# A change to a kernel

A Trainium2 kernel in Tile. Each change is traced through the code before it is run; then its result is given, and at the end why.

## The inputs

From the reference program:

~~~python
D_MODEL = 1024
BATCH = 1
SEQ = 1024
DEPTH = 1
PLE_DIM = 256
ATTN_HEADS = 8
ATTN_KV_HEADS = 2
ATTN_HEAD_DIM = 64
ATTN_GROUPS = ATTN_HEADS // ATTN_KV_HEADS
WINDOW = 128
ATTN_BLOCK = 128
ROPE_THETA = 10000.0
DN_HEADS = 4
DN_HEAD_DIM = 128
DN_CONV = 4
DN_CHUNK = 64
D_FF = 4 * D_MODEL
EPS = 1e-6
ATTN_Q = ATTN_HEADS * ATTN_HEAD_DIM
ATTN_KV = ATTN_KV_HEADS * ATTN_HEAD_DIM
DN_W = DN_HEADS * DN_HEAD_DIM
MIX_WIDTH = ATTN_Q + DN_W
SPLIT_SIZES = (ATTN_Q, ATTN_KV, ATTN_KV, DN_W, DN_W, DN_W, DN_W, DN_HEADS, DN_HEADS)
D_IN = sum(SPLIT_SIZES)
CONV_CH = 3 * DN_W
kernel_name = "hybrid_swa_sink_gated_deltanet_block"
_drawn_inputs = setup_inputs
def setup_inputs(seed: int = 0) -> dict:
    key = jax.random.key(seed)
    ks = jax.random.split(key, 20)
    f32 = jnp.float32
    nrm = lambda k, shape, s: jax.random.normal(k, shape, f32) * s
    gain = lambda k, shape: 1.0 + 0.02 * jax.random.normal(k, shape, f32)
    dt = jnp.exp(jax.random.uniform(ks[6], (DEPTH, DN_HEADS), f32, np.log(1e-3), np.log(1e-1)))
    return {
        "x": nrm(ks[0], (BATCH, SEQ, D_MODEL), 1.0),
        "p": nrm(ks[1], (DEPTH, BATCH, SEQ, PLE_DIM), 1.0),
        "norm_mix": gain(ks[2], (DEPTH, D_MODEL)),
        "w_in": nrm(ks[3], (DEPTH, D_MODEL, D_IN), D_MODEL ** -0.5),
        "conv_w": nrm(ks[4], (DEPTH, DN_CONV, CONV_CH), DN_CONV ** -0.5),
        "a_log": jnp.log(jax.random.uniform(ks[5], (DEPTH, DN_HEADS), f32, 1.0, 16.0)),
        "dt_bias": dt + jnp.log(-jnp.expm1(-dt)),
        "dn_norm": gain(ks[7], (DEPTH, DN_HEAD_DIM)),
        "sinks": nrm(ks[8], (DEPTH, ATTN_HEADS), 0.5),
        "w_o": nrm(ks[9], (DEPTH, MIX_WIDTH, D_MODEL), MIX_WIDTH ** -0.5),
        "norm_mlp": gain(ks[10], (DEPTH, D_MODEL)),
        "w_up": nrm(ks[11], (DEPTH, D_MODEL, D_FF), D_MODEL ** -0.5),
        "w_down": nrm(ks[12], (DEPTH, D_FF, D_MODEL), D_FF ** -0.5),
        "norm_ple": gain(ks[13], (DEPTH, D_MODEL)),
        "w_ple_gate": nrm(ks[14], (DEPTH, D_MODEL, D_MODEL), D_MODEL ** -0.5),
        "w_ple_proj": nrm(ks[15], (DEPTH, PLE_DIM, D_MODEL), PLE_DIM ** -0.5),
        "norm_final": gain(ks[16], (D_MODEL,)),
    }
def setup_inputs(seed=0):
    import zlib
    import numpy as np
    out = dict(_drawn_inputs(seed))
    spreads = {}
    factors = {'norm_mix': 4.063,
     'dn_norm': 6.792,
     'sinks': 200.0,
     'norm_mlp': 11.824,
     'norm_ple': 200.0,
     'norm_final': 23.547,
     'p': 8.0,
     'w_ple_gate': 8.0,
     'w_ple_proj': 8.0}
    for name, (base, spread) in spreads.items():
        noise = np.random.default_rng([zlib.crc32(name.encode()), seed]).standard_normal(out[name].shape)
        drawn = base * np.exp(spread * noise) if base else spread * noise
        out[name] = __import__('jax').numpy.asarray(drawn.astype(out[name].dtype))
    for name, factor in factors.items():
        out[name] = (out[name] * factor).astype(out[name].dtype)
    return out
~~~

## The kernel

This version passes the check below. Parts that the changes do not touch are left out, as marked.

~~~python
from contextlib import ExitStack
import numpy as np
import concourse.bass as bass
import concourse.tile as tile
from concourse import bacc, mybir
from concourse.bass_utils import run_bass_kernel_spmd
from concourse._compat import with_exitstack
F32 = mybir.dt.float32
F32R = mybir.dt.float32r
AF = mybir.ActivationFunctionType
ALU = mybir.AluOpType
AX = mybir.AxisListType
PSUM = bass.MemoryType.PSUM
DRAM = bass.MemoryType.DRAM
P = 128
D = 1024
S = 1024
NT = 8
KT = 8
HB = 512
FF = 4096
EPS = 1e-6
# ... lines 23 to 29 stand in the diff
    shape[dim] = n
    return a.to_broadcast(shape)
@with_exitstack
def hybrid_block(ctx, tc, t, out, dbg=None):
    nc = tc.nc
    V, A, G, T, SY = nc.vector, nc.scalar, nc.gpsimd, nc.tensor, nc.sync
    cnt = [0]
    def nm(s):
        cnt[0] += 1
        return f"{s}{cnt[0]}"
    def pool(name, bufs=1, **k):
        return ctx.enter_context(tc.tile_pool(name=name, bufs=bufs, **k))
    cp = pool("cp")
    wraw = pool("wraw", bufs=2)
    wsp = pool("wsp", bufs=4)
    keep = pool("keep")
    cvp = pool("cvp", bufs=2)
    dram = pool("dram", space=DRAM)
    psg = pool("psg", bufs=4, space=PSUM)
    psd = pool("psd", bufs=3, space=PSUM)
    pse = pool("pse", bufs=1, space=PSUM)
    def bank(p=psg):
        return p.tile([P, 512], F32, tag="b", name=nm("bk"))
    def ctile(shape, name, dt=F32):
        return cp.tile(shape, dt, tag=name, name=name)
    R1 = keep.tile([P, 8192], F32R, tag="R1", name="R1")
    H = keep.tile([P, 8228], F32, tag="H", name="H")
    AT = keep.tile([P, 4096], F32, tag="AT", name="AT")
    con = ctile([P, K_END], "con")
    ident = con[:, K_ID:K_ID + P]
    mle = con[:, K_LE:K_LE + P]
    mgt = con[:, K_GT:K_GT + P]
    ones = ctile([P, P], "ones")
    V.memset(ones, 1.0)
# ... lines 64 to 69 left out
    mgtR = ctile([P, P], "mgtR", F32R)
    rows = ctile([P, 144], "rows")
    A.dma_start(rows, t["rows"].partition_broadcast(P))
    A.dma_start(con, t["con"])
# ... lines 74 to 82 left out
    zero = cvp.tile([P, HB], F32, tag="cv", name="zero")
    G.memset(zero, 0.0)
    for x in XD:
        G.dma_start(x.rearrange("y (a b) -> (y a) b", a=2), zero)
    def split(hi, lo, src, lo_eng, src_for_hi=None):
        A.copy(hi, src)
        lo_eng.tensor_tensor(lo, src, hi.bitcast(F32), op=ALU.subtract)
    def wunit(src, n=512, lo_eng=None, sp=None, rp=None):
        raw = (rp or wraw).tile([P, 512], F32, tag="raw", name=nm("raw"))
        SY.dma_start(raw[:, :n], src)
        w = (sp or wsp).tile([P, 2, 512], F32R, tag="w", name=nm("w"))
# ... lines 94 to 96 left out
    def mm3(o, lh, rh, first, last):
        for i, (a, b) in enumerate(PASSES):
            T.matmul(o, lh(a), rh(b), start=first and i == 0, stop=last and i == 2)
    def uview(u, b, kt):
        o = (b * KT + kt) * HB
        return u[:, o:o + HB]
    def gemm_b(srcs, u, evac, lo_eng=None):
        bs = [bank() for _ in range(4)]
# ... lines 105 to 111 left out
    def gemm_a(srcs, u, evac, n=512, lo_eng=None, step=None, mid=None):
        bs = [bank() for _ in range(4)]
# ... lines 114 to 124 left out
    def wcol(c0, n=512):
        return lambda kt: t["w_in"][kt * P:(kt + 1) * P, c0:c0 + n]
    rsb = ctile([P, HB], "rsb")
    def slot(n):
        return AT[:, n * HB:(n + 1) * HB]
    def u_step(hb, u, eng):
        def step(kt):
            xr = slot(4 + (kt + 2) % 3 + 1 if kt else 4) if hb else slot(kt)
            acc = slot(4 * hb)
            SY.dma_start(xr, t["xT"][kt * P:(kt + 1) * P, hb * HB:(hb + 1) * HB])
            g = gmix[:, kt:kt + 1]
            A.activation(uview(u, 0, kt), xr, AF.Copy, scale=g)
            V.scalar_tensor_tensor(uview(u, 1, kt), xr, g, uview(u, 0, kt).bitcast(F32),
                                   op0=ALU.mult, op1=ALU.subtract)
            A.activation(xr, xr, AF.Square)
            if kt:
                eng.tensor_tensor(acc, acc, xr, op=ALU.add)
        return step
    def u_rstd(hb, xp):
        acc = slot(4 * hb)
        b = bank(psd)
        for tt in range(4):
            T.matmul(b[:, tt:tt + 1], acc[:, tt * P:(tt + 1) * P], ones[:, 0:1],
                     start=True, stop=True)
        ms = xp.tile([P, 4], F32, tag="ms", name=nm("ms"), bufs=2)
        V.tensor_scalar(ms, b[:, 0:4], 1.0 / D, EPS, op0=ALU.mult, op1=ALU.add)
        r = rstd[:, hb * 4:hb * 4 + 4]
        G.tensor_tensor(r, ms, mhalf[:, 0:4], op=ALU.pow)
    def rows_rstd(hb):
        dg = cvp.tile([P, 4, P], F32, tag="cv", name=nm("dg"))
        for tt in range(4):
            V.tensor_scalar(dg[:, tt], ident, rstd[:, hb * 4 + tt:hb * 4 + tt + 1], None,
                            op0=ALU.mult)
        b = bank(psd)
        for tt in range(4):
            T.matmul(b[:, tt * P:(tt + 1) * P], ones, dg[:, tt], start=True, stop=True)
        A.copy(rsb, b)
    def rs(tt):
        return rstd[:, tt:tt + 1]
    def conv_evac(kind, hb, dst, cvp):
        def evac(m, b):
            j = kind * 4 + m
            x = dst[:, m]
            G.tensor_copy(x[:, 0:3], halo[:, j])
            V.tensor_tensor(x[:, 3:3 + HB], b, rsb, op=ALU.mult)
            if hb == 0:
                G.tensor_copy(halo[:, j], x[:, HB:HB + 3])
            cv = cvp.tile([P, HB], F32, tag="cv", name=nm("cv"))
            A.activation(cv, x[:, 0:HB], AF.Copy, scale=cw[:, j, 0:1])
            for i in range(1, 4):
                V.scalar_tensor_tensor(cv if i < 3 else x[:, 3:], x[:, i:i + HB], cw[:, j, i:i + 1],
                                       cv, op0=ALU.mult, op1=ALU.add)
# ... lines 177 to 181 left out
    XW = 4 * (HB + 3)
    k0, v0, q0 = (h4(H[:, i * XW:(i + 1) * XW]) for i in range(3))
    zs = h4(H[:, 3 * XW:3 * XW + 2048])
    def z_evac(hb):
        def evac(m, b):
            V.tensor_scalar(zs[:, m], b, rs(hb * 4 + m), None, op0=ALU.mult)
            if m == 3:
                A.activation(zs, zs, AF.Silu)
                for i in range(4):
                    z = zs[:, i].rearrange("p (h d) -> p h d", h=4)
                    G.tensor_tensor(z, z, bc(normw, 1, 4), op=ALU.mult)
        return evac
    px = ExitStack()
    dn = px.enter_context(tc.tile_pool(name="dn", bufs=1))
# ... lines 196 to 198 left out
    atx = tc.tile_pool(name="atp", bufs=1, side="right")
    atp = atx.__enter__()
    tab = atp.tile([P, 2, NT, 32], F32, tag="tab", name="tab")
    A.dma_start(tab, t["rope"])
    amask = atp.tile([P, 256], F32, tag="amask", name="amask")
    A.dma_start(amask, t["amask"])
    vA = atp.tile([P, NT, P], F32, tag="vA", name="vA")
    kT = atp.tile([P, S], F32, tag="kT", name="kT")
    kraw = {}
    r8 = ctile([P, NT], "r8")
    def kv_evac(hb):
        def evac(m, b):
            tt = hb * 4 + m
            kraw[tt] = atp.tile([P, P], F32, tag="kraw", name=nm("kraw"), bufs=4)
            A.activation(kraw[tt], b[:, 0:P], AF.Copy, scale=rs(tt))
            A.activation(vA[:, tt], b[:, P:2 * P], AF.Copy, scale=rs(tt))
            A.activation(ba[:, tt], b[:, 2 * P:NKV], AF.Copy, scale=rs(tt))
        return evac
    def aq_evac(hb):
        def evac(m, b):
            tt = hb * 4 + m
            A.activation(slot(tt), b, AF.Copy, scale=r8[:, tt:tt + 1])
        return evac
    def rope(x, n, tt, eng):
        ra = atp.tile([P, n, 2, 32], F32, tag=f"ra{n}", name=nm("ra"))
        rb = atp.tile([P, n, 2, 32], F32, tag=f"rb{n}", name=nm("rb"))
        x4 = x.rearrange("p (h e d) -> p h e d", h=n, e=2)
        cos, sin = tab[:, 0, tt], tab[:, 1, tt]
        fl = lambda y: y.rearrange("p h e d -> p (h e) d")
        eng.tensor_tensor(fl(ra), fl(x4), bc(cos, 1, 2 * n), op=ALU.mult)
        eng.tensor_tensor(fl(rb), fl(x4), bc(sin, 1, 2 * n), op=ALU.mult)
        eng.tensor_tensor(x4[:, :, 0], ra[:, :, 0], rb[:, :, 1], op=ALU.subtract)
        eng.tensor_tensor(x4[:, :, 1], ra[:, :, 1], rb[:, :, 0], op=ALU.add)
    def key_prep(tt):
        kr = kraw.pop(tt)
        rope(kr, 2, tt, G)
        b = bank(pse)
        T.transpose(b[:, 0:P], kr, ident)
        A.copy(kT[:, tt * P:(tt + 1) * P], b[:, 0:P])
    def q_rope(tt):
        rope(slot(tt), 8, tt, G)
    aps = [psd, pse]
    def att_q(n):
        qf = slot(n)
# ... lines 243 to 249 stand in the diff
        lo = 0 if n else P
        k0_ = (n - 1) * P + lo
        hs = slice(kv * 4, kv * 4 + 4)
# ... lines 253 to 259 stand in the diff
                T.matmul(b[:, i, lo:256], qT[r, gp * 2 + i], kT[r, k0_:(n + 1) * P],
                         start=True, stop=True)
            for i in range(2):
                g = gp * 2 + i
                V.tensor_tensor_reduce(
                    out=s[:, g, lo:256], in0=b[:, i, lo:256], in1=amask[:, lo:256],
                    scale=1.0, scalar=NEG, op0=ALU.add, op1=ALU.max,
                    accum_out=mx[:, g:g + 1])
        V.tensor_tensor(mx, mx, sinkB[:, hs], op=ALU.max)
        V.tensor_scalar(mx, mx, -1.0, None, op0=ALU.mult)
        V.tensor_tensor(es, sinkB[:, hs], mx, op=ALU.add)
        A.activation(es, es, AF.Exp)
        for g in range(4):
            A.activation(s[:, g, lo:256], s[:, g, lo:256], AF.Exp, bias=mx[:, g:g + 1],
                         accum_out=sm[:, g:g + 1])
        V.tensor_tensor(sm, sm, es, op=ALU.add)
        V.reciprocal(sm, sm)
        V.tensor_tensor(s[:, :, lo:256], s[:, :, lo:256], bc(sm, 2, 256 - lo), op=ALU.mult)
        return s
    def att_pt(n, s):
        pts = {}
        for kb in (0, 1) if n else (1,):
            b = bank(aps[0])
            for g in range(4):
                T.transpose(b[:, g * P:(g + 1) * P], s[:, g, kb * P:(kb + 1) * P], ident)
            pt = atp.tile([P, 512], F32, tag="pt", name=nm("pt"), bufs=4)
            (A.copy if kb else V.tensor_copy)(pt, b)
            pts[kb] = pt
        return pts
    def att_pv(n, pts):
        b = bank(aps[1])
        kbs = (0, 1) if n else (1,)
        for kb in kbs:
            for kv in range(2):
                T.matmul(b[kv * 64:kv * 64 + 64, :],
                         vA[:, n - 1 + kb, kv * 64:kv * 64 + 64], pts[kv][kb],
                         start=kb == kbs[0], stop=kb == kbs[-1])
        A.copy(slot(n), b)
    def attention(ns, *ps):
        aps[:] = ps
        units = [(n, kv) for n in ns for kv in range(2)]
        qT, ss, pts = {}, {}, {}
        for i in range(len(units) + 1):
            if i < len(units):
                n, kv = units[i]
                if kv == 0:
                    qT[n] = att_q(n)
                ss[i] = att_scores(n, kv, qT[n])
            if i:
                n, kv = units[i - 1]
                pts[kv] = att_pt(n, ss.pop(i - 1))
                if kv:
                    att_pv(n, pts)
    def rstd_of(hb):
        def f():
            u_rstd(hb, atp)
            h = slice(hb * 4, hb * 4 + 4)
            V.tensor_scalar(r8[:, h], rstd[:, h], 0.125, None, op0=ALU.mult)
        return f
    def dt_(shape, name, p=dn, bufs=None, dt=F32):
        return p.tile(shape, dt, tag=name, name=nm(name), bufs=bufs)
    A.copy(mgtR, mgt)
    A.activation(nea, nea, AF.Exp)
# ... lines 323 to 329 stand in the diff
        s = {}
        z = ba[:, hb * 4:hb * 4 + 4]
        v44 = lambda x: x.rearrange("p (t h) -> p t h", t=4)
        beta = w("beta")
        A.activation(v44(beta), z[:, :, 0:4], AF.Exp, scale=-1.0)
        V.tensor_scalar(beta, beta, 1.0, None, op0=ALU.add)
        V.reciprocal(beta, beta)
        a_, e_, f_, g_ = w("sa"), w("se"), w("sf"), w("gg")
        V.tensor_tensor(v44(a_), z[:, :, 4:8], bc(dtb, 1, 4), op=ALU.add)
        V.tensor_scalar(e_, a_, -1.0, None, op0=ALU.mult)
        V.tensor_tensor(e_, e_, a_, op=ALU.min)
        V.tensor_scalar(a_, a_, 0.0, None, op0=ALU.max)
        A.activation(e_, e_, AF.Exp)
        V.tensor_scalar(f_, e_, 2.0, None, op0=ALU.add)
        V.reciprocal(f_, f_)
        V.tensor_tensor(e_, e_, f_, op=ALU.mult)
        V.tensor_tensor(f_, e_, e_, op=ALU.mult)
        V.tensor_scalar(g_, f_, 1.0 / 17.0, None, op0=ALU.mult)
        for i in (15, 13, 11, 9, 7, 5, 3):
            V.scalar_tensor_tensor(g_, g_, 1.0 / i, f_, op0=ALU.add, op1=ALU.mult)
        V.scalar_tensor_tensor(g_, g_, 1.0, e_, op0=ALU.add, op1=ALU.mult)
        V.scalar_tensor_tensor(g_, g_, 2.0, a_, op0=ALU.mult, op1=ALU.add)
        V.tensor_tensor(v44(g_), v44(g_), bc(nea, 1, 4), op=ALU.mult)
        gh = dt_([P, 16], "gh", bufs=2, dt=F32R)
        gl = dt_([P, 16], "gl", bufs=2, dt=F32R)
# ... lines 355 to 366 stand in the diff
        return s
    def norms(s, q, k, ps):
        b = bank(ps)
        for i, x in enumerate((q, k)):
# ... lines 371 to 414 stand in the diff
        ssq, ssk = s["ss"][:, 0], s["ss"][:, 1]
        V.reciprocal(rk2, ssk)
        V.tensor_tensor(bb, s["beta"], rk2, op=ALU.mult)
        b = bank(ps)
        T.transpose(b[0:16, 0:P], bb, ident)
        bT = dt_([16, P], "bT", bufs=1)
        A.copy(bT, b[0:16, 0:P])
        SY.dma_start(s["BD"], bT)
        LS = dt_([P, 16, 16], "LS")
        bS = dt_([P, 16], "bS")
        for x in range(2):
            d, y = slice(x * 64, x * 64 + 64), slice(x * 16, x * 16 + 16)
            SY.dma_start(LS[d], s["LD"].rearrange("y (s c) -> y s c", s=32)[:, y, y])
            SY.dma_start(bS[d], s["BD"].rearrange("x (b c) -> (x b) c", b=4)[:, y])
        V.tensor_tensor(LS, LS, bc(bS, 1, 16), op=ALU.mult)
        XS = dt_([P, 16, 16], "XS")
        G.memset(XS, 0.0)
        G.memset(XS.rearrange("y i j -> y (i j)")[:, 0:256:17], 1.0)
        for j in range(15):
            n, m = 15 - j, j + 1
            tp = dt_([P, 64], "tp", bufs=1)[:, 0:n * m].rearrange("y (i k) -> y i k", i=n)
            V.tensor_tensor(tp, bc(LS[:, j, j + 1:16], 2, m), bc(XS[:, j, 0:m], 1, n), op=ALU.mult)
            V.tensor_tensor(XS[:, j + 1:16, 0:m], XS[:, j + 1:16, 0:m], tp, op=ALU.subtract)
        for x in range(2):
            d, y = slice(x * 64, x * 64 + 64), slice(x * 16, x * 16 + 16)
            SY.dma_start(s["XD"].rearrange("y (i j) -> y i j", i=32)[:, y, y], XS[d])
        G.tensor_tensor(rk, ssk, mhalf, op=ALU.pow)
        sc4 = dt_([P, 4, 2, 2, 2], "sc4", bufs=2)
        v = lambda x: x.rearrange("p (t g h) -> p t g h", t=4, g=2)
        V.tensor_tensor(sc4[:, :, :, 0], v(bb), v(s["eG"]), op=ALU.mult)
        V.tensor_tensor(sc4[:, :, :, 1], v(s["beta"]), v(rk), op=ALU.mult)
        V.reciprocal(c2d, ssq)
        V.tensor_scalar(c2d, c2d, 1.0 / (128.0 * 128.0), None, op0=ALU.mult)
# ... lines 448 to 488 stand in the diff
            T.transpose(b[:, (2 + i) * P:(3 + i) * P], v[:, grp * 2 + i, sl], ident)
        b4 = b.rearrange("p (x d) -> p x d", x=4)
# ... lines 491 to 569 stand in the diff
        V.tensor_tensor(ss, ss, s["cc"][:, j:j + 2], op=ALU.mult)
        for i in range(2):
            h = grp * 2 + i
            V.scalar_tensor_tensor(o[:, i], o[:, i], ss[:, i:i + 1], zs[:, tt, h * P:(h + 1) * P],
# ... lines 574 to 581 stand in the diff
            live = []
            for g in gens:
                try:
                    next(g)
                    live.append(g)
                except StopIteration:
# ... lines 588 to 603 stand in the diff
            hi, lo = uview(R1, 0, g), uview(R1, 1, g)
            if g >= 4 and hb:
                src = AT[:, (g - 4) * HB:(g - 3) * HB]
            else:
                a = zs if g >= 4 else h4(AT[:, hb * 2048:hb * 2048 + 2048])
                src = a.rearrange("p t (h s) -> p t h s", h=4)[:, :, g % 4]
                hi, lo = (x.rearrange("p (t s) -> p t s", t=4) for x in (hi, lo))
            split(hi, lo, src, V)
    def z1_evac(m, b):
        if m == 0:
            mix_split(0, 4)
            mix_split(0, 0)
        z_evac(1)(m, b)
    gemm_a(wcol(CQ), U0, aq_evac(0), step=u_step(0, U0, V), mid=rstd_of(0))
    gemm_a(wcol(CKV, NKV), U0, kv_evac(0), n=NKV)
    rows_rstd(0)
    for tt in range(4):
        key_prep(tt)
    for tt in range(4):
        q_rope(tt)
    attention(range(4), psd, pse)
    gemm_b(wcol(CDK), U0, conv_evac(1, 0, k0, cvp))
    gemm_b(wcol(CDQ), U0, conv_evac(0, 0, q0, cvp))
    gemm_a(wcol(CQ), U1, aq_evac(1), step=u_step(1, U1, G), mid=rstd_of(1))
    gemm_a(wcol(CKV, NKV), U1, kv_evac(1), n=NKV)
    for tt in range(4, 8):
        key_prep(tt)
    for tt in range(4, 8):
# ... lines 632 to 638 stand in the diff
    gemm_a(wcol(CDZ), U0, z_evac(0))
    if dbg:
        SY.dma_start(dbg["attn"], AT)
    up0.__exit__(None, None, None)
    atx.__exit__(None, None, None)
    du = px.enter_context(tc.tile_pool(name="du", bufs=2))
# ... lines 645 to 654 stand in the diff
    gemm_b(wcol(CDK), U1, conv_evac(1, 1, k1, cvp), lo_eng=G)
    gemm_b(wcol(CDQ), U1, conv_evac(0, 1, q1, cvp), lo_eng=G)
    norms(s1, q1, k1, pse)
    for tt in range(4):
        interleave([pre(s1, dx, tt, q1, k1, pse)])
    inverse(s1, pse)
    if dbg:
        SY.dma_start(dbg["dnT0"], zs.rearrange("p t (h s) -> p t h s", h=4))
    gemm_b(wcol(CDV), U1, conv_evac(2, 1, v1, cvp), lo_eng=G)
    gemm_a(wcol(CDZ), U1, z1_evac, lo_eng=G)
    pairs(s1, 1, q1, k1, v1)
    if dbg:
        SY.dma_start(dbg["dnT1"], h4(AT[:, 0:2048]))
    def hview(tt):
        return H[:, tt * D:(tt + 1) * D]
    def w_out(hb):
        for tt in range(hb * 4, hb * 4 + 4):
            A.dma_start(hview(tt), t["x"][tt * P:(tt + 1) * P])
        if hb:
            mix_split(hb, 0)
            mix_split(hb, 4)
        for nh in range(2):
            def evac(m, b):
                hv = hview(hb * 4 + m)[:, nh * 512:(nh + 1) * 512]
                V.tensor_tensor(hv, b, hv, op=ALU.add)
# ... lines 680 to 683 left out
    if dbg:
        SY.dma_start(dbg["h1"], H[:, :8192])
# ... lines 686 to 691 left out
    gB = AT[:, 0:D]
    def rms_rows(src, ssq_col, junk):
        A.activation(junk, src, AF.Square, accum_out=ssq_col)
        V.tensor_scalar(ssq_col, ssq_col, 1.0 / D, EPS, op0=ALU.mult, op1=ALU.add)
        G.tensor_tensor(ssq_col, ssq_col, mhalf[:, 0:1], op=ALU.pow)
    ssm = [ctile([P, NT], f"ssm{i}") for i in range(3)]
    nat = [AT[:, D:2 * D], AT[:, 2 * D:3 * D]]
    def norm_T(tt, which, dst):
# ... lines 700 to 702 left out
        V.scalar_tensor_tensor(m, hview(tt), c, gB, op0=ALU.mult, op1=ALU.mult)
        for q in range(2):
            b = bank(psd)
            for i in range(4):
                T.transpose(b[:, i * P:(i + 1) * P], m[:, (q * 4 + i) * P:(q * 4 + i + 1) * P], ident)
            b4 = b.rearrange("p (i s) -> p i s", i=4)
            hi, lo = dst(0, q), dst(1, q)
            A.copy(hi, b4)
            V.tensor_tensor(lo, b4, hi.bitcast(F32), op=ALU.subtract)
    A.dma_start(gB, t["norm_mlp"].partition_broadcast(P))
    for tt in range(NT):
        hb, m = divmod(tt, 4)
# ... lines 715 to 717 left out
    seq = [psg, psd, psg, psd, psg, psd, psg, pse]
    def bank2():
        par[0] = (par[0] + 1) % 8
        return bank(seq[par[0]])
    def quad():
        par[0] = 1 - min(par[0], 1)
        return [bank(psg if par[0] or i < 0 else (psd if i < 3 else pse)) for i in range(4)]
    def wunit2(src, k2, c0):
        raw = wraw.tile([P, 512], F32, tag="raw", name=nm("raw"))
        SY.dma_start(raw.rearrange("p (k n) -> p k n", k=2),
                     src.rearrange("(k p) n -> p k n", p=P)[:, k2 * 2:k2 * 2 + 2, c0:c0 + 256])
        w = wsp.tile([P, 2, 512], F32R, tag="w", name=nm("w"))
        split(w[:, 0], w[:, 1], raw, G if k2 % 2 else V)
        return w
    def relu2(b, c, m, hb):
        if m % 2:
            r = cvp.tile([P, 512], F32, tag="cv", name=nm("r"))
        else:
            r = AT[:, 3 * D + 512 * hb:3 * D + 512 * hb + 512]
        A.activation(r, b, AF.Relu)
        V.scalar_tensor_tensor(r, b, 0.0, r, op0=ALU.max, op1=ALU.mult)
        hi = aT[:, 0, m, hb * HB:(hb + 1) * HB]
        lo = aT[:, 1, m, hb * HB:(hb + 1) * HB]
        split(hi, lo, r, G)
    for c in range(FF // 512):
# ... lines 743 to 756 left out
        for nh in range(2):
            wd = []
            for hb in range(2):
                bs = quad()
                for kt in range(4):
                    if hb == 0:
                        wd.append(wunit(t["w_down"][c * 512 + kt * P:c * 512 + (kt + 1) * P,
                                                    nh * 512:(nh + 1) * 512],
                                        sp=wdn, lo_eng=G if kt % 2 else V))
                    for m in range(4):
                        tk = slice(hb * HB + m * P, hb * HB + (m + 1) * P)
                        mm3(bs[m], lambda a: aT[:, a, kt, tk], lambda b: wd[kt][:, b],
                            kt == 0, kt == 3)
                for m in range(4):
                    hv = hview(hb * 4 + m)[:, nh * 512:(nh + 1) * 512]
                    V.tensor_tensor(hv, bs[m], hv, op=ALU.add)
    if dbg:
        SY.dma_start(dbg["h2"], H[:, :8192])
    WG = {}
    for kt in range(KT):
        for nh in range(2):
# ... lines 778 to 780 left out
            raw = wdn.tile([P, 512], F32, tag="rawg", name=nm("rawg"), bufs=2)
            SY.dma_start(raw, t["w_gate"][kt * P:(kt + 1) * P, nh * 512:(nh + 1) * 512])
            split(m[:, o:o + 512], m[:, o + 512:o + 1024], raw, G if nh else V)
# ... lines 784 to 788 left out
    gF = AT[:, 3 * D:4 * D]
# ... lines 790 to 792 left out
    for tt in range(NT):
        nT = aTf[:, (tt % 4) * 2048:(tt % 4 + 1) * 2048].rearrange("p (b k s) -> p b k s", b=2, k=KT)
        norm_T(tt, 1, lambda b, q: nT[:, b, q * 4:q * 4 + 4])
        pr = wraw.tile([P, 512], F32, tag="raw", name=nm("pr"))
        SY.dma_start(pr[:, 0:256].rearrange("p (k s) -> p k s", k=2),
                     t["pT"].rearrange("(k p) s -> p k s", p=P)[:, :, tt * P:(tt + 1) * P])
        pw = wdn.tile([P, 2, 512], F32R, tag="w", name=nm("pw"))
        split(pw[:, 0, 0:256], pw[:, 1, 0:256], pr[:, 0:256], V)
        pT = pw.rearrange("p b (k s) -> p b k s", k=4)
        bg = [bank2() for _ in range(2)]
        bp = [bank2() for _ in range(2)]
        for nh in range(2):
            for kt in range(2):
                mm3(bp[nh], lambda a: pT[:, a, kt], lambda b: WP[kt, nh][:, b], kt == 0, kt == 1)
        for nh in range(2):
            for kt in range(KT):
                mm3(bg[nh], lambda a: nT[:, a, kt], lambda b: WG[kt, nh][b], kt == 0, kt == KT - 1)
        hv = hview(tt)
        for nh in range(2):
            cs = slice(nh * 512, (nh + 1) * 512)
            sg = nat[tt % 2][:, cs]
            A.activation(sg, bg[nh], AF.Sigmoid)
            V.tensor_tensor(sg, sg, bp[nh], op=ALU.mult)
            G.tensor_tensor(hv[:, cs], hv[:, cs], sg, op=ALU.add)
        c = ssm[2][:, tt:tt + 1]
        rms_rows(hv, c, nat[tt % 2])
        V.scalar_tensor_tensor(hv, hv, c, gF, op0=ALU.mult, op1=ALU.mult)
        SY.dma_start(out[tt * P:(tt + 1) * P], hv)
    px.close()
# ... lines 822 to 837 stand in the diff
    half = 32
    inv = (np.float32(1.0) / np.power(np.float32(10000.0),
                                      np.arange(half, dtype=np.float32) * np.float32(2.0 / 64)))
    ang = np.arange(S, dtype=np.float32)[:, None] * inv.astype(np.float32)[None, :]
    cos, sin = np.cos(ang), np.sin(ang)
    tab = np.stack([cos, sin]).reshape(2, NT, P, 32).transpose(2, 0, 1, 3).astype(np.float32)
    return c, amask, np.ascontiguousarray(tab)
def _layout(inp):
    f = {k: np.asarray(v) for k, v in inp.items()}
    con, amask, tab = _consts()
    w = f["w_in"][0]
    aq = w[:, 0:512].reshape(D, 2, 4, 64).transpose(0, 2, 1, 3).reshape(D, 512)
    w_in = np.concatenate([aq, w[:, 512:768], w[:, 2816:2824], w[:, 768:2816]], axis=1)
    wo = f["w_o"][0]
    wo_a = wo[0:512].reshape(2, 4, 64, D).transpose(1, 0, 2, 3).reshape(512, D)
    rows = np.concatenate([f["a_log"][0], f["dt_bias"][0], f["sinks"][0], f["dn_norm"][0]])
    d = dict(
        x=f["x"][0], xT=f["x"][0].T, pT=f["p"][0, 0].T,
        norm_mix=f["norm_mix"][0].reshape(KT, P).T,
        w_in=w_in,
        conv_w=f["conv_w"][0].T.reshape(12, P, 4).transpose(1, 0, 2),
        rows=rows, w_o=np.concatenate([wo_a, wo[512:]], axis=0),
        norm_mlp=f["norm_mlp"][0], w_up=f["w_up"][0], w_down=f["w_down"][0],
        norm_ple=f["norm_ple"][0], w_gate=f["w_ple_gate"][0], w_proj=f["w_ple_proj"][0],
        norm_final=f["norm_final"], con=con, amask=amask, rope=tab,
# ... lines 863 to 874 left out
~~~

## The check

Each version is built for the chip and then run in the instruction-level simulator with its race detector on. The run must end, and the outputs must be finite and agree with the reference within bounds. A version can fail by a data race, a semaphore race, a deadlock, NaN or inf, wrong values, a read of memory that it has not written, or a refusal by the build. The simulator fills memory that was never written with NaN and refuses most reads of bytes that still belong to an earlier tile. Tile gives a tile its slot at its first write; tiles of one tag take their slots in the order in which the code first writes them, while other ready work may be reordered; a deadlock over slots is found when the kernel is built.

## Change 1, to the kernel above

~~~diff
--- before.py
+++ after.py
@@ -23,7 +23,7 @@
 NEG = -1.0e30
 CQ, CKV, CDQ, CDK, CDV, CDZ = 0, 512, 776, 1288, 1800, 2312
 NKV = 264
-K_ID, K_LE, K_GT, K_E0, K_E1, K_OFF, K_OFF2, K_MLE, K_END = 0, 128, 256, 384, 512, 640, 704, 768, 832
+K_ID, K_LE, K_GT, K_OFF, K_OFF2, K_SEL, K_END = 0, 128, 256, 384, 448, 512, 576
 def bc(ap, dim, n):
     a = ap.unsqueeze(dim)
     shape = list(a.shape)
@@ -243,7 +243,7 @@
         b = bank(aps[0])
         for g in range(4):
             T.transpose(b[:, g * P:(g + 1) * P], qf[:, g * P:(g + 1) * P], ident)
-        qT = atp.tile([P, 4, P], F32, tag="qT", name=nm("qT"), bufs=2)
+        qT = atp.tile([P, 4, P], F32, tag="qT", name=nm("qT"), bufs=1)
         A.copy(qT, b.rearrange("p (g s) -> p g s", g=4))
         return qT
     def att_scores(n, kv, qT):
@@ -253,7 +253,7 @@
         r = slice(kv * 64, kv * 64 + 64)
         st = lambda x: atp.tile([P, 4], F32, tag=x, name=nm(x), bufs=3)
         mx, sm, es = st("mx"), st("sm"), st("es")
-        s = atp.tile([P, 4, 256], F32, tag="s", name=nm("s"), bufs=3)
+        s = atp.tile([P, 4, 256], F32, tag="s", name=nm("s"), bufs=2)
         for gp in range(2):
             b = bank(aps[0]).rearrange("p (g s) -> p g s", g=2)
             for i in range(2):
@@ -323,7 +323,7 @@
     V.tensor_scalar(nea, nea, -1.0, None, op0=ALU.mult)
     dnT = [lambda tt: zs[:, tt].rearrange("p (h s) -> p h s", h=4),
            lambda tt: h4(AT[:, 0:2048])[:, :, tt * P:(tt + 1) * P]]
-    mleL = con[:, K_MLE:K_MLE + 64]
+    sel = [con[:, K_SEL + 32 * i:K_SEL + 32 * i + 32] for i in range(2)]
     offL = [con[:, K_OFF:K_OFF + 64], con[:, K_OFF2:K_OFF2 + 64]]
     def scalars(hb):
         w = lambda name: dt_([P, 16], name, bufs=2)
@@ -355,12 +355,12 @@
         A.copy(gh, g_)
         V.tensor_tensor(gl, g_, gh.bitcast(F32), op=ALU.subtract)
         b = bank(psd)
-        for i, m in enumerate((K_LE, K_GT, K_E0, K_E1)):
-            T.matmul(b[:, i * 16:i * 16 + 16], con[:, m:m + P], g_, start=True, stop=True)
-        ex = dt_([P, 4, 16], "ex", bufs=2)
-        A.activation(ex, b[:, 0:64].rearrange("p (i t) -> p i t", i=4), AF.Exp)
-        s.update(beta=beta, gh=gh, gl=gl, eG=ex[:, 0], eR=ex[:, 1], eL=(ex[:, 2], ex[:, 3]),
-                 ss=dt_([P, 2, 16], "ss", bufs=2), KE=[None] * 4, ATt=[None] * 4)
+        for i, m in enumerate((mle, mgt, ones)):
+            T.matmul(b[:, i * 16:i * 16 + 16], m, g_, start=True, stop=True)
+        ex = dt_([P, 3, 16], "ex", bufs=2)
+        A.activation(ex, b[:, 0:48].rearrange("p (i t) -> p i t", i=3), AF.Exp)
+        s.update(beta=beta, gh=gh, gl=gl, eG=ex[:, 0], eR=ex[:, 1], eL=ex[:, 2],
+                 ss=dt_([P, 2, 16], "ss", bufs=2), KE=[None] * 4, AT=[None] * 4)
         s["LD"] = dram.tile([64, 1024], F32, tag="LD", name=nm("LD"), bufs=2)
         s["XD"] = XD[hb]
         s["BD"] = dram.tile([16, P], F32, tag="BD", name=nm("BD"), bufs=2)
@@ -371,44 +371,42 @@
             for h in range(4):
                 sq = cvp.tile([P, HB], F32, tag="cv", name=nm("sq"))
                 A.activation(sq, x[:, h, 3:], AF.Square)
-                for tt in range(4):
-                    o = i * 16 + tt * 4 + h
-                    T.matmul(b[:, o:o + 1], sq[:, tt * P:(tt + 1) * P], ones[:, 0:1],
-                             start=True, stop=True)
-        V.tensor_scalar(s["ss"], b[:, 0:32].rearrange("p (i x) -> p i x", i=2), EPS, None,
-                        op0=ALU.add)
+                T.matmul(b[h * 32:h * 32 + 32, :], sel[i], sq, start=i == 0, stop=i == 1)
+        sb = cvp.tile([P, HB], F32, tag="cv", name=nm("sb"))
+        A.copy(sb, b)
+        b = bank(ps)
+        for tt in range(4):
+            T.transpose(b[:, tt * P:(tt + 1) * P], sb[:, tt * P:(tt + 1) * P], ident)
+        for i in range(2):
+            V.tensor_scalar(s["ss"][:, i].rearrange("p (t h) -> p t h", t=4),
+                            b.rearrange("p (t h x) -> p x t h", t=4, h=4)[:, i], EPS, None,
+                            op0=ALU.add)
     def pre(s, kap, tt, q, k, ps):
-        c4 = slice(tt * 4, tt * 4 + 4)
-        rD = dt_([P, 2, 4, 64], "rD", bufs=1, dt=F32R)
+        rD = dt_([P, 2, 4, P], "rD", bufs=1, dt=F32R)
         for i, g in enumerate(("gh", "gl")):
-            G.tensor_tensor(rD[:, i], bc(mleL, 1, 4), bc(s[g][:, c4].bitcast(F32), 2, 64),
-                            op=ALU.mult)
+            G.tensor_tensor(rD[:, i], bc(mle, 1, 4),
+                            bc(s[g][:, tt * 4:tt * 4 + 4].bitcast(F32), 2, P), op=ALU.mult)
         b = bank(ps)
         for i in range(2):
-            T.matmul(b[:, 0:256], mgtR, rD[:, i].rearrange("p h c -> p (h c)"),
-                     start=i == 0, stop=i == 1)
-        yield
-        et = dt_([P, 4, 64], "et", bufs=2)
-        A.activation(et, b[:, 0:256].rearrange("p (h c) -> p h c", h=4), AF.Exp)
-        G.tensor_tensor(et, et, bc(mleL, 1, 4), op=ALU.mult)
-        b = bank(ps)
+            T.matmul(b, mgtR, rD[:, i].rearrange("p h c -> p (h c)"), start=i == 0, stop=i == 1)
+        yield
+        et = dt_([P, 4, P], "et", bufs=1)
+        A.activation(et, b.rearrange("p (h c) -> p h c", h=4), AF.Exp)
+        G.tensor_tensor(et, et, bc(mle, 1, 4), op=ALU.mult)
+        ka = dt_([P, 2, 4, P], "ka", kap, bufs=4)
+        s["KE"][tt], s["AT"][tt] = ka[:, 0], ka[:, 1]
+        sl = slice(3 + tt * P, 3 + (tt + 1) * P)
         for j, x in enumerate((k, q)):
+            b = bank(ps)
             for h in range(4):
-                for c in range(2):
-                    cs = slice(3 + tt * P + c * 64, 3 + tt * P + c * 64 + 64)
-                    o = (j * 4 + h) * 64
-                    T.matmul(b[c * 64:c * 64 + 64, o:o + 64], k[:, h, cs], x[:, h, cs],
-                             start=True, stop=True)
-        yield
-        ka = dt_([P, 2, 4, 64], "ka", kap, bufs=4)
-        V.tensor_tensor(ka.rearrange("p j h c -> p j (h c)"),
-                        b.rearrange("p (j x) -> p j x", j=2),
-                        bc(et.rearrange("p h c -> p (h c)"), 1, 2), op=ALU.mult)
-        s["KE"][tt], s["ATt"][tt] = ka[:, 0], ka[:, 1]
-        ld = s["LD"].rearrange("(t h b) (s c) -> t b s h c", t=4, h=4, s=32)
-        for blk in range(4):
-            c0 = (blk % 2) * 32
-            SY.dma_start(ld[tt, blk], ka[blk * 32:blk * 32 + 32, 0, :, c0:c0 + 32])
+                T.matmul(b[:, h * P:(h + 1) * P], k[:, h, sl], x[:, h, sl], start=True, stop=True)
+            V.tensor_tensor(ka[:, j], b.rearrange("p (h c) -> p h c", h=4), et, op=ALU.mult)
+            yield
+            if j == 0:
+                ld = s["LD"].rearrange("(t h b) (s c) -> t b s h c", t=4, h=4, s=32)
+                for blk in range(4):
+                    r = slice(blk * 32, blk * 32 + 32)
+                    SY.dma_start(ld[tt, blk], ka[r, 0, :, r])
     def inverse(s, ps):
         w = lambda name: dt_([P, 16], name, bufs=2)
         rk2, rk, c2d, cc, bb = w("rk2"), w("rk"), w("c2d"), w("cc"), w("bb")
@@ -448,41 +446,64 @@
         G.tensor_tensor(cc, ssq, mhalf, op=ALU.pow)
         V.tensor_scalar(cc, cc, 128.0 ** -0.5, None, op0=ALU.mult)
         s.update(bb=bb, sc4=sc4, c2d=c2d, cc=cc)
-    def fetch(s, tt, f):
-        X = Xt[tt % 2]
+    def merge(s, tt):
+        KE, X = s["KE"][tt], Xt[tt % 2]
+        rr = [slice(c * 64, c * 64 + 64) for c in range(2)]
+        bbt = s["bb"][:, tt * 4:tt * 4 + 4]
+        fl = lambda x: x.rearrange("p h c -> p (h c)")
+        q4 = lambda x: x.rearrange("p (h c) -> p h c", h=4)
+        w = lambda name, bufs=1: dt_([P, 4, 64], name, du, bufs=bufs)
+        def mm4(o, lh, rh):
+            for h in range(4):
+                for r in rr:
+                    T.matmul(o[r, h], lh(r, h), rh(r, h), start=True, stop=True)
         xd = s["XD"].rearrange("(t h b) (i j) -> t b i h j", t=4, h=4, i=32)
         for blk in range(4):
             c0 = (blk % 2) * 32
             SY.dma_start(X[blk * 32:blk * 32 + 32, :, c0:c0 + 32], xd[tt, blk])
-        fl = lambda x: x.rearrange("p h c -> p (h c)")
-        XT = dt_([P, 4, 64], "XT", du, bufs=2)
+        XT, bo = w("XT"), [w("bo0"), w("bo1")]
         V.transpose(fl(XT), fl(X))
-        bo = [dt_([P, 4, 64], f"bo{x}", du, bufs=2 - x) for x in range(2)]
         for x in range(2):
-            G.tensor_tensor(bo[x], bc(offL[x], 1, 4), bc(s["bb"][:, tt * 4:tt * 4 + 4], 2, 64),
-                            op=ALU.mult)
+            G.tensor_tensor(bo[x], bc(offL[x], 1, 4), bc(bbt, 2, 64), op=ALU.mult)
         b = bank(psd)
+        b0, b1 = q4(b[:, 0:256]), q4(b[:, 256:512])
+        mm4(b0, lambda r, h: KE[r, h, r], lambda r, h: X[r, h])
+        Y1 = w("Y1")
+        V.tensor_tensor(Y1, b0, bo[1], op=ALU.mult)
+        yield
+        mm4(b1, lambda r, h: XT[r, h], lambda r, h: Y1[r, h])
+        X2, XT2 = w("X2"), w("XT2")
+        V.tensor_tensor(X2, X, b1, op=ALU.subtract)
+        V.transpose(fl(XT2), fl(X2))
+        yield
+        b = bank(psd)
+        b0, b1 = q4(b[:, 0:256]), q4(b[:, 256:512])
+        mm4(b0, lambda r, h: KE[r, h, r], lambda r, h: X2[r, h])
+        Y = w("Y")
+        V.tensor_tensor(Y, b0, bo[0], op=ALU.mult)
+        yield
+        lo, up = rr
+        mm4(b1, lambda r, h: Y[r, h], lambda r, h: XT2[r, h])
+        b = bank(psd)
+        b2, b3 = q4(b[:, 0:256]), q4(b[:, 256:512])
         for h in range(4):
-            for c in range(2):
-                r = slice(c * 64, c * 64 + 64)
-                T.matmul(b[r, h * 64:h * 64 + 64], s["KE"][tt][r, h], X[r, h], start=True, stop=True)
-        Y1 = dt_([P, 4, 64], "Y1", du, bufs=1)
-        V.tensor_tensor(fl(Y1), b[:, 0:256], fl(bo[1]), op=ALU.mult)
+            T.matmul(b2[lo, h], XT2[lo, h], Y[lo, h], start=True, stop=True)
+        for r in rr:
+            V.tensor_tensor(KE[r, :, r], XT2[r], b1[r], op=ALU.subtract)
+        X4 = w("X4")
+        V.tensor_tensor(X4[lo], X2[lo], b2[lo], op=ALU.subtract)
         yield
         for h in range(4):
-            for c in range(2):
-                r = slice(c * 64, c * 64 + 64)
-                T.matmul(b[r, 256 + h * 64:320 + h * 64], XT[r, h], Y1[r, h], start=True, stop=True)
-        X2 = dt_([P, 4, 64], "X2", du, bufs=2)
-        XT2 = dt_([P, 4, 64], "XT2", du, bufs=2)
-        V.tensor_tensor(fl(X2), fl(X), b[:, 256:512], op=ALU.subtract)
-        V.transpose(fl(XT2), fl(X2))
-        f[tt] = (X2, XT2, bo[0])
-        yield
-    def prep(s, tt, grp, q, k, v, f, res):
+            T.matmul(b3[up, h], KE[lo, h, up], X4[lo, h], start=True, stop=True)
+        V.tensor_tensor(X4[up], b3[up], bc(bbt, 2, 64)[up], op=ALU.mult)
+        yield
+        for h in range(4):
+            T.matmul(b2[lo, h], X4[up, h], KE[up, h, up], start=True, stop=True)
+        A.activation(KE[lo, :, up], b2[lo], AF.Copy, scale=-1.0)
+        yield
+    def prep(s, tt, grp, q, k, v, res):
         sl = slice(3 + tt * P, 3 + (tt + 1) * P)
-        hs = slice(grp * 2, grp * 2 + 2)
-        X, XT, bo = f
+        TT = s["KE"][tt][:, grp * 2:grp * 2 + 2]
         b = bank(psd)
         for i in range(2):
             T.transpose(b[:, i * P:(i + 1) * P], k[:, grp * 2 + i, sl], ident)
@@ -491,79 +512,51 @@
         kvs = dt_([P, 4, P], "kvs", du)
         V.tensor_tensor(kvs, b4, bc(s["sc4"][:, tt, grp].rearrange("p a h -> p (a h)"), 2, P),
                         op=ALU.mult)
-        kd = dt_([P, 2, P], "kd", du, bufs=4)
+        kd = dt_([P, 2, P], "kd", du, bufs=3)
         V.tensor_tensor(kd, b4[:, 0:2], bc(s["eR"][:, tt * 4 + grp * 2:tt * 4 + grp * 2 + 2], 2, P),
                         op=ALU.mult)
         yield
+        b4 = bank(psd).rearrange("p (x d) -> p x d", x=4)
+        for i in range(2):
+            T.matmul(b4[:, i], TT[:, i], kvs[:, 2 + i], start=True, stop=True)
+            T.matmul(b4[:, 2 + i], kvs[:, i], TT[:, i], start=True, stop=True)
+        u = dt_([P, 2, P], "u", du, bufs=3)
+        A.copy(u, b4[:, 0:2])
+        W = dt_([P, 2, P], "W", du, bufs=3)
+        A.copy(W, b4[:, 2:4])
+        res[grp] = (kd, u, W)
+    def scan(s, hb, tt, grp, q, pr):
+        hs = slice(grp * 2, grp * 2 + 2)
+        sl = slice(3 + tt * P, 3 + (tt + 1) * P)
+        kd, u, W = pr
+        j = tt * 4 + grp * 2
+        b4 = bank(psd).rearrange("p (x d) -> p x d", x=4)
+        for i in range(2):
+            T.matmul(b4[:, i], W[:, i], St[:, grp * 2 + i], start=True, stop=True)
+        for i in range(2):
+            T.matmul(b4[:, 2 + i], q[:, grp * 2 + i, sl], St[:, grp * 2 + i], start=True, stop=True)
+        vn = dt_([P, 2, P], "vn", du)
+        V.tensor_tensor(vn, u, b4[:, 0:2], op=ALU.subtract)
+        o = dt_([P, 2, P], "oS", du)
+        for i in range(2):
+            A.activation(o[:, i], b4[:, 2 + i], AF.Copy, scale=s["eG"][:, j + i:j + i + 1])
+        yield
         b = bank(psd)
-        for i in range(2):
-            for c in range(2):
-                r = slice(c * 64, c * 64 + 64)
-                T.matmul(b[r, i * 64:i * 64 + 64], s["KE"][tt][r, grp * 2 + i],
-                         X[r, grp * 2 + i], start=True, stop=True)
-        Y = dt_([P, 2, 64], "Y", du)
-        V.tensor_tensor(Y, b[:, 0:128].rearrange("p (h c) -> p h c", h=2), bo[:, hs], op=ALU.mult)
-        yield
-        for i in range(2):
-            for c in range(2):
-                r = slice(c * 64, c * 64 + 64)
-                T.matmul(b[r, P + i * 64:P + i * 64 + 64], Y[r, i], XT[r, grp * 2 + i],
-                         start=True, stop=True)
-        TT = TTt[grp]
-        for c in range(2):
-            r = slice(c * 64, c * 64 + 64)
-            V.tensor_tensor(TT[r, :, r], XT[r, hs],
-                            b[r, 128:256].rearrange("p (h c) -> p h c", h=2), op=ALU.subtract)
-        yield
-        b = bank(psd)
-        for i in range(2):
-            T.matmul(b[:, i * P:(i + 1) * P], TT[:, i], kvs[:, 2 + i], start=True, stop=True)
-            T.matmul(b[:, (2 + i) * P:(3 + i) * P], kvs[:, i], TT[:, i], start=True, stop=True)
-        u = dt_([P, 2, P], "u", du, bufs=4)
-        A.copy(u, b[:, 0:256].rearrange("p (h d) -> p h d", h=2))
-        WQ = dt_([P, 2, 4, 64], "WQ", du, bufs=3)
-        A.copy(WQ[:, :, 0:4:3], b[:, 256:512].rearrange("p (h x c) -> p h x c", h=2, x=2))
-        V.tensor_copy(WQ[:, :, 1:3].rearrange("p h x c -> p h (x c)"), q[:, hs, sl])
-        res[grp] = (kd, u, WQ)
-    def scan(s, hb, tt, grp, pr):
-        hs = slice(grp * 2, grp * 2 + 2)
-        kd, u, WQ = pr
-        vn = dt_([P, 2, P], "vn", du)
-        oS = dt_([P, 2, P], "oS", du)
-        for c in range(2):
-            r = slice(c * 64, c * 64 + 64)
-            ro = slice(64 - c * 64, 128 - c * 64)
-            b4 = bank(psd).rearrange("p (x d) -> p x d", x=4)
-            for i in range(2):
-                T.matmul(b4[:, i], WQ[:, i, 2 * c:2 * c + 2].rearrange("p x c -> p (x c)"),
-                         St[:, grp * 2 + i], start=True, stop=True)
-            V.tensor_tensor(vn[r], u[r], b4[r, 0:2], op=ALU.subtract)
-            for i in range(2):
-                j = tt * 4 + grp * 2 + i
-                A.activation(oS[r, i], b4[ro, i], AF.Copy, scale=s["eG"][r, j:j + 1])
-            yield
-            for i in range(2):
-                T.matmul(b4[:, 2 + i], kd[r, i], vn[r, i], start=True, stop=True)
-            for i in range(2):
-                j = tt * 4 + grp * 2 + i
-                h = grp * 2 + i
-                V.scalar_tensor_tensor(St[:, h], St[:, h], s["eL"][c][:, j:j + 1], b4[:, 2 + i],
-                                       op0=ALU.mult, op1=ALU.add)
-            yield
-        b = bank(psd)
-        for i in range(2):
-            for c in range(2):
-                r = slice(c * 64, c * 64 + 64)
-                T.matmul(b[r, i * P:(i + 1) * P], s["ATt"][tt][r, grp * 2 + i], vn[r, i],
-                         start=True, stop=True)
-        o = oS
-        V.tensor_tensor(o, b[:, 0:256].rearrange("p (h d) -> p h d", h=2), oS, op=ALU.add)
+        b4 = b.rearrange("p (x d) -> p x d", x=4)
+        for i in range(2):
+            T.matmul(b4[:, i], kd[:, i], vn[:, i], start=True, stop=True)
+        for i in range(2):
+            T.matmul(b4[:, 2 + i], s["AT"][tt][:, grp * 2 + i], vn[:, i], start=True, stop=True)
+        for i in range(2):
+            h = grp * 2 + i
+            V.scalar_tensor_tensor(St[:, h], St[:, h], s["eL"][:, j + i:j + i + 1], b4[:, i],
+                                   op0=ALU.mult, op1=ALU.add)
+        V.tensor_tensor(o, b4[:, 2:4], o, op=ALU.add)
         yield
         ss = dt_([P, 2], "oss", du)
         for i in range(2):
             j_ = dt_([P, P], "junk", bufs=1)
             A.activation(j_, o[:, i], AF.Square, accum_out=ss[:, i:i + 1])
-        j = tt * 4 + grp * 2
         V.tensor_tensor(ss, ss, s["c2d"][:, j:j + 2], op=ALU.mult)
         V.tensor_scalar(ss, ss, EPS, None, op0=ALU.add)
         G.tensor_tensor(ss, ss, mhalf[:, 0:2], op=ALU.pow)
@@ -574,8 +567,8 @@
                                    op0=ALU.mult, op1=ALU.mult)
         yield
         for i in range(2):
-            T.transpose(b[:, (2 + i) * P:(3 + i) * P], o[:, i], ident)
-        A.copy(dnT[hb](tt)[:, hs], b[:, 256:512].rearrange("p (h s) -> p h s", h=2))
+            T.transpose(b4[:, i], o[:, i], ident)
+        A.copy(dnT[hb](tt)[:, hs], b4[:, 0:2])
     def interleave(gens):
         gens = list(gens)
         while gens:
@@ -588,16 +581,16 @@
                     pass
             gens = live
     def pairs(s, hb, q, k, v):
-        res, f = {}, {}
-        interleave([fetch(s, 0, f)])
-        interleave([prep(s, 0, g, q, k, v, f[0], res) for g in range(2)] + [fetch(s, 1, f)])
+        res = {}
+        interleave([merge(s, 0)])
+        interleave([prep(s, 0, g, q, k, v, res) for g in range(2)] + [merge(s, 1)])
         for tt in range(4):
             cur, res = res, {}
-            gens = [scan(s, hb, tt, g, cur[g]) for g in range(2)]
+            gens = [scan(s, hb, tt, g, q, cur[g]) for g in range(2)]
             if tt < 3:
-                gens += [prep(s, tt + 1, g, q, k, v, f[tt + 1], res) for g in range(2)]
+                gens += [prep(s, tt + 1, g, q, k, v, res) for g in range(2)]
             if tt < 2:
-                gens.append(fetch(s, tt + 2, f))
+                gens.append(merge(s, tt + 2))
             interleave(gens)
     def mix_split(hb, g0):
         for g in range(g0, g0 + 4):
@@ -632,7 +625,8 @@
         q_rope(tt)
     s0 = scalars(0)
     norms(s0, q0, k0, psd)
-    interleave(pre(s0, dn, tt, q0, k0, psd) for tt in range(4))
+    for tt in range(4):
+        interleave([pre(s0, dn, tt, q0, k0, psd)])
     inverse(s0, psd)
     attention(range(4, 8), psd, pse)
     gemm_b(wcol(CDV), U0, conv_evac(2, 0, v0, cvp))
@@ -645,10 +639,10 @@
     dx = px.enter_context(tc.tile_pool(name="dx", bufs=1, side="right"))
     St = dt_([P, 4, P], "St", du, bufs=1)
     Xt = [dt_([P, 4, 64], f"Xt{i}", du, bufs=1) for i in range(2)]
-    TTt = [dt_([P, 2, P], f"TTt{i}", du, bufs=1) for i in range(2)]
-    for x in [St] + Xt + TTt:
+    for x in [St] + Xt:
         G.memset(x, 0.0)
-    k1, v1, q1 = (dt_([P, 4, HB + 3], f"x{i}1", dx) for i in "kvq")
+    k1, q1 = (dt_([P, 4, HB + 3], f"x{i}1", dx) for i in "kq")
+    v1 = q0
     rows_rstd(1)
     s1 = scalars(1)
     pairs(s0, 0, q0, k0, v0)
@@ -822,16 +816,14 @@
 def _consts():
     c = np.zeros((P, K_END), np.float32)
     i = np.arange(P)
-    same = (i[:, None] // 64) == (i[None, :] // 64)
     c[:, K_ID:K_ID + P] = np.eye(P)
-    c[:, K_LE:K_LE + P] = same & (i[:, None] <= i[None, :])
-    c[:, K_GT:K_GT + P] = same & (i[:, None] > i[None, :])
-    c[:, K_E0:K_E0 + P] = (i[:, None] < 64) & (i[None, :] >= 0)
-    c[:, K_E1:K_E1 + P] = (i[:, None] >= 64) & (i[None, :] >= 0)
+    c[:, K_LE:K_LE + P] = i[:, None] <= i[None, :]
+    c[:, K_GT:K_GT + P] = i[:, None] > i[None, :]
     j = np.arange(64)
     c[:, K_OFF:K_OFF + 64] = (i[:, None] % 64 >= 32) & (j[None, :] < 32)
     c[:, K_OFF2:K_OFF2 + 64] = ((i[:, None] % 64) // 16 == j[None, :] // 16 + 1) & (j[None, :] % 32 < 16)
-    c[:, K_MLE:K_MLE + 64] = (i[:, None] % 64) <= j[None, :]
+    c[:, K_SEL] = 1.0
+    c[:, K_SEL + 33] = 1.0
     q = i[:, None]
     kk = np.arange(256)[None, :] - P
     amask = np.where((kk <= q) & (q - kk < 128), 0.0, NEG).astype(np.float32)
~~~

### Trace

**Step 1. Hunks, in order.**
- Constants: `K_E0`, `K_E1`, `K_MLE` go, `K_SEL` comes, and `K_END` drops from 832 to 576.
- `att_q`, `att_scores`: `qT` bufs 2→1, `s` bufs 3→2.
- `mleL` becomes `sel`, two [128,32] slices.
- `scalars`: three matmuls `(mle, mgt, ones)`; `ex` is [P,3,16]; `eL` is one slice.
- `norms`: row sums through `sel` into partitions `h*32`, then four transposes.
- `pre`: `rD`, `et`, `ka` widen from 64 to 128 columns; `et` bufs 1.
- `fetch` becomes `merge`, with new tags `Y` and `X4` in `du`, and KE overwritten in place.
- `prep`, `scan`: one 128-row chunk; `kd`, `u`, `W` at bufs 3; `WQ` and `TTt` go.
- `pairs`, sequential `pre`, `v1 = q0`, and masks without `same`.

**Step 2. Constants.** `K_SEL`=512 and `K_END`=576 leave 64 columns. `c[:, K_SEL]` is column 0 of `sel[0]`; `K_SEL + 33` is column 1 of `sel[1]`. Both are inside.

**Step 3. Attention slots.** Unit i=2 calls `att_q(1)`. The last reader of the first `qT` is `att_scores` at i=1, earlier in the code. At trip i, `s[i]` needs the slot of `s[i-2]`, whose last reader is `att_pt` at trip i-1. Two slots suffice, and so does one `qT`.

**Step 4. `norms`.** For i=0, each h writes `b[h*32:h*32+32, :]` with `start` true; for i=1, `start` is false. Does the start of h=1 clear h=0's bits? The Trainium skill's PSUM page makes the clear per bank and 32-partition quadrant; each h owns one quadrant, so the four groups are independent. M=32 fills every quadrant, so `A.copy(sb, b)` reads only written data. After transposition the column is `tt*128 + h*32 + x`, matching `"p (t h x) -> p x t h"`; x=0 is q and x=1 is k, as `ssq, ssk` expect. With `pse` at one buffer, the second `bank(ps)` follows the copy that frees the first.

**Step 5. `scalars`.** With the unmasked `mle`, `eG` is the exponential of the sum over i≤p, `eR` over i>p, and `eL` over all 128. `ones` is memset before. The slice 0:48 matches three groups of 16.

**Step 6. `pre`.** `rD` holds (i≤c)·g; with `mgtR` the product is the sum over p<i≤c. The mask then zeroes p>c, so KE[up, lo] is exactly zero. Output is 512 fp32 columns, one bank. For `j == 0` the DMA takes `ka[r, 0, :, r]`, [32,4,32], equal to `ld[tt, blk]`; `ka[:, 0]` was written before it. Four `ka` slots per pool hold four tt: `dn` for s0, `dx` for s1.

**Step 7. `merge` algebra.** X holds inverses of the 16-blocks inside 32-blocks. `b0` is KEᵀX, and `Y1` applies `bo[1]`. `b1` is X·Y1, so `X2 = X - X·Y1`. X2 is still block diagonal by 32, so `V.transpose` of 32×32 blocks is its transpose. The second round has `Y` as lhsT and `XT2` as rhs, giving (X2·Y)ᵀ, so `KE[r, :, r]` becomes the transposed 64-inverse. `b2[lo]` is X2·Y untransposed, so `X4[lo]` is T_A. `b3[up]` is KE[lo, up]ᵀT_A, and multiplying by `bbt` gives L_BA·T_A. The last product, `X4[up]` against the already inverted `KE[up, h, up]`, is (T_B·L_BA·T_A)ᵀ; `scale=-1.0` gives the correct sign. `KE[lo,:,up]` is read by the `b3` matmuls before this overwrite.

**Step 8. PSUM in `merge`.** Could two row tiles write one bank and quadrant at once? `b2[lo]` is first written from rows 0–63 and later from rows 64–127. Between them lie `V.tensor_tensor(X4[lo], X2[lo], b2[lo], …)`, the `b3` matmuls that read `X4[lo]`, and the `X4[up]` write that the last matmul reads. The second write is therefore ordered by data. `b3[up]` lies in other quadrants. Each Vector instruction has one PSUM operand, and its SBUF inputs start at matching partitions.

**Step 9. `prep` and `scan` algebra.** `TT` = Tᵀ, so `u` = T·(scaled v), and `W` is (T·scaled k)ᵀ with `eG` inside `sc4`. `vn = u - W·S`; `o` starts as eG·(q·S) and gains ATᵀ·vn. State becomes `eL`·S + kdᵀ·vn, with q·S read before the update. This is the 128-chunk form of the same recurrence.

**Step 10. Slots of `kd`.** Stage tt=0 holds kd1 and kd2 for the scans; `prep` writes kd3 and kd4 with three slots. kd4's write comes in round 1, while kd1's last reader is the round-2 matmul `kd[:, i], vn[:, i]`. Is that a cycle? Number the `psd` banks: scans 1, 2; preps 3, 4; merge 5; round-2 scans 6, 7; preps 8, 9; merge 10, 11. Bank 4's first write is a transpose that needs no kd; it is held until kd4 is written. Bank 5 needs one of the slots freed by 1 to 3, and bank 6 the remaining one. Bank 3 is freed once kd3 is written into the free third slot. So the matmul of 6 runs, kd1 is released, kd4 is written, bank 4 frees and 7 follows. Bank 8 waits for bank 5, freed by `X2`, which depends on merge's own operands. Banks 6 and 7 last until the final transposes, which need nothing later. In stage 1, kd5 takes kd2's slot and kd6 waits for kd3 in the same manner. No cycle. `u` and `W` are read in round 1, before their fourth writes.

**Step 11. Order of `merge` and `prep`.** `merge(1)` ends in the interleave before stage 0, where `prep(1)` reads it. Merges never overlap in code, so bufs=1 tags recycle.

**Step 12. `v1 = q0`.** `conv_evac(2, 1, v1, …)` writes q0's part of H after `pairs(s0, …)` has issued its last q0 reads; Tile orders the overlap. The printed `w_out`, which refills H, is defined after `pairs(s1, …)`.

**Step 13. Space.** First phase: `dn` gains 8192 (`ka`), 2048 (`rD`), 0 (`et`), and loses 128 (`ex`); `atp` loses 2048 and 4096; `con` loses 1024. Net +2944 bytes. Visible sums: `keep` 82064; `wraw`, `wsp`, `cvp` 24576; `atp` about 37,200; `dn` about 28,400; `cp` about 6,800. U0's allocation is left out; at its viewed size, 32768, the total is about 211,800 of about 212,800. This is tight and not fully closable because lines are missing. Second phase: `dx` changes by 8192−8240 and `du` shrinks about 10 KiB, offsetting `dn`.

**Step 14. Weighing.** No wrong value, race or cycle was found. The riskiest new access is the in-place KE rewrite with `b2[lo]` reused, closed by the `X4[lo]` to `X4[up]` dependency; the residual risk is the roughly 1 KiB of first-phase space. The forecast is a pass, with a build refusal for space as the main alternative.

Verdict before the run: it passes the check (chance of passing: 80 in 100).

### Result

The version passed the check.

## Why change 1 passed

A near version deadlocked:

~~~text
DeadlockException: Deadlock detected!
Tile XS739_3838 (needed by I-3839, InstMemset from kernel.py::429) is waiting for a slot of tag 'XS' of pool 'dn' (bufs=1); all of that tag's slots are held by XS327_1847.
Tile et305_1758 (needed by I-1759, InstActivation from kernel.py::394) is waiting for a slot of tag 'et' of pool 'dn' (bufs=1); all of that tag's slots are held by et302_1748.
Tile bk304_1752 (needed by I-1753, InstMatmult from kernel.py::402) is waiting for a slot of tag 'b' of pool 'psd' (bufs=3); all of that tag's slots are held by bk297_1733, bk299_1739, bk301_1745.
[cut]
~~~

From that version to this one:

~~~diff
--- before.py
+++ after.py
@@ -626,5 +626,6 @@
     s0 = scalars(0)
     norms(s0, q0, k0, psd)
-    interleave(pre(s0, dn, tt, q0, k0, psd) for tt in range(4))
+    for tt in range(4):
+        interleave([pre(s0, dn, tt, q0, k0, psd)])
     inverse(s0, psd)
     attention(range(4, 8), psd, pse)
~~~

The easiest place to break is `pre`, which the change gives `et` at `bufs=1`. Code plus message give the rule: a one-slot tile must not wait for its release on work that needs a bank which only the next such tile frees.

Near version: `interleave` starts all four `pre`, each taking a `psd` bank before its first `yield`. On resuming, tt=0 writes `et302`, freeing its own bank, which likely lets tt=3's bank in. The three slots then hold `bk297`, `bk299`, `bk301`, evidently the first banks of tt=1, 2, 3. `bk304`, tt=0's first `k`/`q` bank, needs one of them. The next to free is tt=1's, by the activation writing `et305`; that waits for `et302`, whose release needs the multiplies into `ka` that read `bk304` and tt=0's later `q` bank. The cycle closes. The `XS` line is likely downstream.

In this version `interleave([pre(s0, dn, tt, q0, k0, psd)])` runs one `pre` to its end. Both `V.tensor_tensor(ka[:, j], …, et, …)` precede the next `et`, and no later tt takes a bank ahead of the two banks that they read.

The earlier kernel also interleaved four, but had `et` at `bufs=2`: the second `et` could be written and free tt=1's bank without waiting for the first.

On a chip. No chip run of this version is shown, and a pass in the simulator leaves that open.

The trace in hindsight. No step traced the deciding hunk: step 1 names "sequential `pre`" and step 6 checks `pre`'s values and `ka` slots, not `et` at one slot against three `psd` banks. Step 14's "No wrong value, race or cycle was found" thus left out the likeliest cycle.

Step 8 is false in "Each Vector instruction has one PSUM operand": the two `V.transpose` calls in `merge` have none. Step 1 is false in calling `Y` a new tag in `du`: the old `prep` already wrote a `Y` there. Step 9's `vn = u - W·S` drops a transpose: with `W` as the stationary operand the matmul gives Wᵀ·S.

Step 10's `kd` and bank count holds on recount. Step 13's sums hold: 8192+2048−128−2048−4096−1024 = 2944; `du` falls from 27,648 to 17,408 bytes in the changed tags. Its total assumed U0's size from left-out lines; the pass settles that space sufficed. Step 12 leans partly on unseen `w_out` lines.

To carry over. When a change cuts a tag to one slot inside interleaved generators that share PSUM banks, list which banks are held at each `yield`, and check that releasing the one-slot tile needs no bank that only its next writer frees.
